# A change to a kernel

A Trainium2 kernel in raw Bass. Each change is traced through the code before it is run; then its result is given, and at the end why.

## The inputs

From the reference program:

~~~python
D_MODEL = 1024
BATCH = 1
SEQ = 1024
DEPTH = 1
HEAD_DIM = 64
CONV_WIDTH = D_MODEL // 2
CONV_K = 3
N_Q_HEADS = (D_MODEL // 2) // HEAD_DIM
N_KV_HEADS = 2
Q_PER_KV = N_Q_HEADS // N_KV_HEADS
ATTN_WIDTH = N_Q_HEADS * HEAD_DIM
KV_WIDTH = N_KV_HEADS * HEAD_DIM
MIX_WIDTH = CONV_WIDTH + ATTN_WIDTH
IN_WIDTH = 3 * CONV_WIDTH + ATTN_WIDTH + 2 * KV_WIDTH
WINDOW = 128
BLOCK = 128
N_BUCKETS = 32
MAX_DISTANCE = 128
N_EXPERTS = 32
TOP_K = 4
D_FF = D_MODEL
SWIGLU_LIMIT = 7.0
SWIGLU_ALPHA = 1.702
MOE_BLOCK = 128
EPS = 1e-5
kernel_name = "hymba_conv_swa_sink_t5_moe_block"
_drawn_inputs = setup_inputs
def setup_inputs(seed: int = 0) -> dict:
    key = jax.random.key(seed)
    ks = jax.random.split(key, 20)
    f32 = jnp.float32
    nrm = lambda k, shape, s: jax.random.normal(k, shape, f32) * s
    return {
        "x": nrm(ks[0], (BATCH, SEQ, D_MODEL), 1.0),
        "norm_mix": 1.0 + nrm(ks[1], (DEPTH, D_MODEL), 0.02),
        "w_in": nrm(ks[2], (DEPTH, D_MODEL, IN_WIDTH), D_MODEL ** -0.5),
        "b_in": nrm(ks[3], (DEPTH, IN_WIDTH), 0.02),
        "conv_w": nrm(ks[4], (DEPTH, CONV_K, CONV_WIDTH), CONV_K ** -0.5),
        "q_norm": 1.0 + nrm(ks[5], (DEPTH, HEAD_DIM), 0.02),
        "k_norm": 1.0 + nrm(ks[6], (DEPTH, HEAD_DIM), 0.02),
        "sinks": nrm(ks[7], (DEPTH, N_Q_HEADS), 1.0),
        "rel_bias": nrm(ks[8], (N_BUCKETS, N_Q_HEADS), 0.1),
        "out_norm_conv": 1.0 + nrm(ks[9], (DEPTH, CONV_WIDTH), 0.02),
        "out_norm_attn": 1.0 + nrm(ks[10], (DEPTH, ATTN_WIDTH), 0.02),
        "w_out": nrm(ks[11], (DEPTH, MIX_WIDTH, D_MODEL), MIX_WIDTH ** -0.5),
        "b_out": nrm(ks[12], (DEPTH, D_MODEL), 0.02),
        "norm_ffn": 1.0 + nrm(ks[13], (DEPTH, D_MODEL), 0.02),
        "w_router": nrm(ks[14], (DEPTH, D_MODEL, N_EXPERTS), D_MODEL ** -0.5),
        "b_router": nrm(ks[15], (DEPTH, N_EXPERTS), 0.01),
        "w1": nrm(ks[16], (DEPTH, N_EXPERTS, D_MODEL, 2 * D_FF), D_MODEL ** -0.5),
        "b1": nrm(ks[17], (DEPTH, N_EXPERTS, 2 * D_FF), 0.02),
        "w2": nrm(ks[18], (DEPTH, N_EXPERTS, D_FF, D_MODEL), D_FF ** -0.5),
        "b2": nrm(ks[19], (DEPTH, N_EXPERTS, D_MODEL), 0.02),
    }
def setup_inputs(seed=0):
    import zlib
    import numpy as np
    out = dict(_drawn_inputs(seed))
    spreads = {}
    factors = {'sinks': 5.325, 'b1': 6.852, 'b2': 7.921}
    for name, (base, spread) in spreads.items():
        noise = np.random.default_rng([zlib.crc32(name.encode()), seed]).standard_normal(out[name].shape)
        drawn = base * np.exp(spread * noise) if base else spread * noise
        out[name] = __import__('jax').numpy.asarray(drawn.astype(out[name].dtype))
    for name, factor in factors.items():
        out[name] = (out[name] * factor).astype(out[name].dtype)
    return out
~~~

## The kernel

This version passes the check below. Parts that the changes do not touch are left out, as marked.

~~~python
from contextlib import ExitStack
import numpy as np
import concourse.bass as bass
from concourse import mybir
ALU = mybir.AluOpType
ACT = mybir.ActivationFunctionType
F32 = mybir.dt.float32
BF16 = mybir.dt.bfloat16
I32 = mybir.dt.int32
U32 = mybir.dt.uint32
AX_X = mybir.AxisListType.X
P = 128
D = 1024
S = 1024
NB = S // P
KD = D // P
# ... lines 17 to 31 left out
ALPHA = 1.702
EPS = 1e-5
MASKED = -1e30
CAP = 256
SIZE_STEP = 8
SIZES = tuple(range(P, 209, SIZE_STEP)) + (CAP,)
TILE = 32
TILES = 3
SLIM = TILES * TILE
PIECES = 12
P1 = 8
LOADS = PIECES // 2
PW = 256
LW = 2 * PW
# ... lines 46 to 51 stand in the diff
C_MASK = C_HOT + REL_W
C_W = C_MASK + REL_W
def constants():
    c = np.zeros((P, C_W), np.float32)
    p = np.arange(P)
    c[:, C_ID:C_ID + P] = np.eye(P)
    c[:, C_TRI:C_TRI + P] = p[:, None] < p[None, :]
    c[:, C_IOTA:C_IOTA + CAP] = np.arange(CAP)
    c[:, C_ONES:C_ONES + P] = 1.0
    c[:, C_E:C_E + NE] = np.arange(NE)
    c[:, C_PART] = p
    c[:, C_STACK:C_STACK + NE] = p[:, None] % NE == np.arange(NE)
    tok = p[:, None] + P * np.arange(NB)[None, :]
    c[:, C_TOK:C_TOK + NB] = tok // 32
# ... lines 66 to 75 left out
    def __init__(self, sem, unit=1, credit=0):
        self.sem, self.unit, self.credit = sem, unit, credit
# ... lines 78 to 81 left out
    def __init__(self, sem, per, credit=0):
        self.sem, self.per, self.credit, self.unit = sem, per, credit * per, 1
# ... lines 84 to 87 left out
        self.sem, self.per, self.n = sem, per, 0
# ... lines 89 to 99 left out
def mixer(nc, x_rows, out_rows, h2_rows, rel_rows, norm_mix, w_in, b_in, conv_w, q_norm, k_norm, sinks,
          rel_bias, out_norm_conv, out_norm_attn, w_out, b_out, norm_ffn, w_router, b_router, const,
          cst, tri_b, ones_b, picked, gates, before, token, limits, marks):
    ident = cst[:, C_ID:C_ID + P]
    with ExitStack() as ctx:
        def sb(name, shape, dt=F32):
            return ctx.enter_context(nc.sbuf_tensor(name, shape, dt))
        def ps(name, shape):
            return ctx.enter_context(nc.psum_tensor(name, shape, F32))
        all_sems = []
        def sem(name):
            all_sems.append(ctx.enter_context(nc.semaphore(name)))
            return all_sems[-1]
        credited = []
        def event(name, unit=1, credit=0):
            e = Event(sem(name), unit, credit)
            if credit:
                credited.append(e)
            return e
        w_in_sb = sb("w_in_sb", [P, KD, IN_W])
        w_out_sb = sb("w_out_sb", [P, KD, D])
        w_router_sb = sb("w_router_sb", [P, KD, NE])
        norm_ffn_row = sb("norm_ffn_row", [P, D])
# ... lines 123 to 131 left out
        b_out_row = sb("b_out_row", [P, D])
# ... lines 133 to 140 left out
        x_in = sb("x_in", [P, D])
        x_res = sb("x_res", [P, D])
        xn = sb("xn", [P, D])
# ... lines 144 to 162 left out
        x1 = sb("x1", [P, D])
        h2 = sb("h2", [P, D])
# ... lines 165 to 207 left out
        cleared = sem("buffers_cleared")
# ... lines 209 to 215 left out
        bias_loaded = sem("bias_loaded")
# ... lines 217 to 303 left out
        late = [
            (b_out_row[:], b_out[0].partition_broadcast(P)),
            (norm_ffn_row[:], norm_ffn[0].partition_broadcast(P)),
            (b_router_row[:], b_router[0].partition_broadcast(P)),
# ... lines 308 to 310 left out
        def wait(eng, e, t):
            eng.wait_ge(e.sem, e.of(t))
        @block.sync
        def _(sp):
            w_rows = w_in[0].rearrange("(k p) n -> p k n", p=P)
            sp.dma_start(x_in[:], x_rows[0:P, :]).then_inc(x_loaded.sem, 16)
            sp.dma_start(cst[:], const[:, 0:C_HOT]).then_inc(cst_loaded, 16)
            for dst, src in early:
                sp.dma_start(dst, src).then_inc(early_loaded, 16)
# ... lines 320 to 326 left out
            sp.dma_start(b_qkv_row[:], b_in[0, QKV0:IN_W].partition_broadcast(P)).then_inc(qkv_b_loaded, 16)
            sp.dma_start(sink_row[:], sinks[0].partition_broadcast(P)).then_inc(sink_loaded, 16)
# ... lines 329 to 337 left out
            for dst, src in late:
                sp.dma_start(dst, src).then_inc(late_loaded, 16)
# ... lines 340 to 342 left out
            def load_residual(t):
                wait(sp, x1_ready, t - 1)
                sp.dma_start(x_res[:], x_rows[bass.ds(t * P, P), :]).then_inc(res_loaded.sem, 16)
            with sp.Fori(1, NB - 1) as t:
                load_residual(t - 1)
                load_block(t, x_rows[bass.ds((t + 1) * P, P), :])
# ... lines 349 to 351 left out
        def _(pool):
            for e in credited:
                pool.sem_inc(e.sem, e.unit * e.credit)
            nc.gpsimd.memset(minus_half[:], -0.5).then_inc(cleared, 1)
            nc.gpsimd.memset(before[:, 0, :], 0.0).then_inc(cleared, 1)
            nc.gpsimd.memset(v_keys[:], 0.0).then_inc(cleared, 1)
            nc.gpsimd.memset(kT[:], 0.0).then_inc(cleared, 1)
            nc.gpsimd.memset(conv_x[:], 0.0).then_inc(cleared, 1)
            pool.wait_ge(cleared, 5)
            def rsqrt(mean, t, src, dst, done):
                wait(pool, mean, t)
                nc.gpsimd.tensor_tensor(dst, src, minus_half[:, 0:src.shape[1]], ALU.pow).then_inc(done.sem, 1)
# ... lines 364 to 367 left out
            pool.wait_ge(bias_loaded, 16)
            ones_row = cst[:, C_ONES:C_ONES + P].unsqueeze(1).broadcast_to([P, NH, P])
# ... lines 370 to 382 left out
            def one_block(t, more, first=False):
# ... lines 384 to 388 left out
                if first:
                    wait(pool, biased[1], t)
                    pool.wait_ge(bias_masked, 1)
                    nc.gpsimd.tensor_tensor(bias_all[:, :, 0:P], bias_prev[:],
                                            cst[:, C_ONES:C_ONES + P].unsqueeze(1).broadcast_to([P, NH, P]),
# ... lines 394 to 411 left out
            with pool.Fori(1, NB - 1) as t:
# ... lines 413 to 415 left out
        def _(act):
# ... lines 417 to 419 left out
            def norm_x(n):
                wait(act, x_rstd, n)
                nc.scalar.activation(xn[:], x_in[:], ACT.Copy, scale=rstd_x).then_inc(x_normed.sem, 1)
            def scale_hT(n):
                wait(act, hT_raw, n - 1)
                for k in range(KD):
                    last = nc.scalar.activation(hT[:, k, :], hT[:, k, :], ACT.Copy, scale=norm_mix_col[:, k:k + 1])
# ... lines 427 to 447 left out
            for dst, src in rows:
                act.dma_start(dst, src).then_inc(rows_loaded, 16)
# ... lines 450 to 454 left out
            nc.scalar.activation(q_scale_col[:], q_norm_col, ACT.Copy, scale=HD ** -0.5).then_inc(scale_made, 1)
            act.wait_ge(rel_stored, 16)
            act.wait_ge(cleared, 5)
            slanted = bass.AP(tensor=rel_rows.tensor, offset=0, ap=[[1, P], [REL_W, NH], [1, 2 * P]])
            act.dma_start(bias_all[:], slanted).then_inc(bias_loaded, 16)
            square_qk(0)
            act.wait_ge(scale_made, 1)
            act.wait_ge(cleared, 5)
            def one_block(t, more):
# ... lines 464 to 469 left out
                nc.scalar.activation(kT[:, :, 1, :], ps_s[:, 512:512 + 2 * P].rearrange("p (v k) -> p v k", v=2),
                                     ACT.Copy, scale=k_norm_col)
                nc.scalar.activation(qT[:, :, ::-1], ps_s[:, 0:512].rearrange("p (h q) -> p h q", h=NH // 2),
                                     ACT.Copy, scale=q_scale_col[:]).then_inc(qT_ready.sem, 1)
# ... lines 474 to 480 left out
                for s in range(HALF, NH):
                    last = nc.scalar.activation(probs[:, s, 0:P], probs[:, s, 0:P], ACT.Copy, scale=rdenom[:, s:s + 1])
# ... lines 483 to 493 left out
                act.dma_start(out_rows[bass.ds(t * P, P), :], x1[:]).then_inc(stored.sem, 16)
                wait(act, h2_ready, t)
                act.dma_start(h2_rows[bass.ds(t * P, P), :], h2[:]).then_inc(stored.sem, 16)
# ... lines 497 to 507 left out
            with act.Fori(0, NB - 1) as t:
# ... lines 509 to 512 left out
        def _(dve):
            def mean(ss, ms, width):
                return nc.vector.tensor_scalar(ms, ss, 1.0 / width, EPS, ALU.mult, ALU.add)
            def x_to_mean(n):
                wait(dve, x_squared, n)
                mean(ss_x, ms_x, D).then_inc(x_mean.sem, 1)
# ... lines 519 to 622 left out
            dve.wait_ge(cleared, 5)
# ... lines 624 to 642 left out
            nc.vector.tensor_copy(tri_b[:], cst[:, C_TRI:C_TRI + P])
            nc.vector.tensor_scalar(keys_in[:, 1, :], cst[:, C_IOTA:C_IOTA + P], cst[:, C_PART:C_PART + 1], P - 0.5,
# ... lines 645 to 648 left out
            nc.vector.tensor_copy(ones_b[:], cst[:, C_ONES:C_ONES + P])
            nc.vector.scalar_tensor_tensor(out=token[:], in0=cst[:, C_TOK:C_TOK + NB], scalar=32.0,
                                           in1=cst[:, C_TOK + NB:C_TOK + 2 * NB], op0=ALU.mult, op1=ALU.add)
            nc.vector.tensor_scalar(limits[:, 0, :], cst[:, C_IOTA:C_IOTA + len(SIZES) - 1], float(SIZE_STEP), float(SIZES[0]),
                                    ALU.mult, ALU.add)
            nc.vector.tensor_scalar(marks[:, 0:len(SIZES)], cst[:, C_IOTA:C_IOTA + len(SIZES)], float(P),
                                    float(P * (2 - len(SIZES)) - P // 2), ALU.mult, ALU.add)
            nc.vector.tensor_copy(marks[:, len(SIZES):], cst[:, C_IOTA:C_IOTA + 1])
            def one_block(t, more, first=False):
# ... lines 658 to 718 left out
                then_wait(t, nc.vector.scalar_tensor_tensor(out=x1[:], in0=ps_s[:, 0:D], scalar=rstd_ca[:, 0:1],
                                                            in1=x_res[:], op0=ALU.mult, op1=ALU.add))
                wait(dve, attn_mixed, t)
                nc.vector.scalar_tensor_tensor(out=x1[:], in0=ps_s[:, D:2 * D], scalar=rstd_ca[:, 1:2],
                                               in1=x1[:], op0=ALU.mult, op1=ALU.add).then_inc(x1_ready.sem, 1)
                wait(dve, x1_squared, t)
                mean(ss_f, ms_f, D).then_inc(f_mean.sem, 1)
# ... lines 726 to 740 left out
                then_wait(t, nc.vector.tensor_tensor(
                    hot[:], cst[:, C_E:C_E + NE].unsqueeze(1).broadcast_to([P, TOP_K, NE]),
                    best_f[:, 0:TOP_K].unsqueeze(2).broadcast_to([P, TOP_K, NE]), ALU.is_equal))
                then_wait(t, nc.vector.tensor_reduce(picked[:, bass.ds(t, 1), :].rearrange("p o e -> p (o e)"),
                                                     hot[:].rearrange("p k e -> p e k"), AX_X, ALU.max))
                nc.vector.tensor_tensor(before[:, bass.ds(t + 1, 1), :].rearrange("p o e -> p (o e)"),
                                        before[:, bass.ds(t, 1), :].rearrange("p o e -> p (o e)"),
                                        picked[:, bass.ds(t, 1), :].rearrange("p o e -> p (o e)"), ALU.add)
# ... lines 749 to 753 left out
                nc.vector.tensor_reduce(gates[:, bass.ds(t, 1), :].rearrange("p o e -> p (o e)"),
# ... lines 755 to 757 left out
            with dve.Fori(1, NB - 1) as t:
# ... lines 759 to 761 left out
        def _(pe):
# ... lines 763 to 819 left out
            def sum_squares(t, joined, ss, i, done):
                wait(pe, joined, t)
                pe.matmul(ps_kv[:, 2 * P + i:2 * P + i + 1], ss[:], cst[:, C_ONES:C_ONES + 1],
# ... lines 823 to 827 left out
            pe.wait_ge(cleared, 5)
# ... lines 829 to 843 left out
            def one_block(t, more):
# ... lines 845 to 881 left out
                for n in range(2):
                    for k in range(CC):
                        last = pe.matmul(ps_s[:, D + n * 512:D + (n + 1) * 512], attnT[:, k, :],
# ... lines 885 to 888 left out
                else:
                    hold_clock(4, cst)
# ... lines 891 to 904 left out
                last = pe.matmul(ps_route, route_parts[:], cst[:, C_STACK:C_STACK + NE], start=True, stop=True)
                last.then_inc(routed.sem, 1)
            with pe.Fori(0, NB - 1) as t:
                one_block(t, True)
            one_block(NB - 1, False)
            hold_clock(3, cst)
def experts(nc, h2_rows, out_rows, w1, b1, w2, b2, cst, tri_b, ones_b, picked, gates, before, token, limits, marks):
    ident = cst[:, C_ID:C_ID + P]
    ones = cst[:, C_ONES:C_ONES + P]
# ... lines 914 to 921 left out
    with ExitStack() as ctx:
        def sb(name, shape, dt=F32):
            return ctx.enter_context(nc.sbuf_tensor(name, shape, dt))
        def ps(name, shape):
            return ctx.enter_context(nc.psum_tensor(name, shape, F32))
        def sem(name):
            return ctx.enter_context(nc.semaphore(name))
        credited = []
        def event(name, unit=1, credit=0):
            e = Event(sem(name), unit, credit)
            if credit:
                credited.append(e)
            return e
        def wait(eng, e, t):
            eng.wait_ge(e.sem, e.of(t))
        w_slot = sb("w_slot", [P, LOADS, KD, 2 * PW])
        b1T = sb("b1T", [P, 2 * P1, NE])
        b2T = sb("b2T", [P, KD, NE])
        b1_cur = sb("b1_cur", [P, 2 * P1])
# ... lines 941 to 946 stand in the diff
        base_row = sb("base_row", [P, P])
        job_row = sb("job_row", [1, 2 * P], I32)
        jobs = sb("jobs", [1, 3], I32)
        iota_b = sb("iota_b", [P, CAP], BF16)
        place_cur = sb("place_cur", [P, NB])
        match = sb("match", [P, NB, CAP], BF16)
        entry = sb("entry", [P, NB, 5], BF16)
        list_sb = sb("list_sb", [P, 2, 5])
        gate_next = sb("gate_next", [P, 2])
        idx_next = sb("idx_next", [P, 2], I32)
        gate_held = sb("gate_held", [P, 2])
        idx_held = sb("idx_held", [P, 2], I32)
        gate_cur = sb("gate_cur", [P, 2])
        idx_cur = sb("idx_cur", [P, 2], I32)
        x_got = sb("x_got", [P, 2, D])
# ... lines 962 to 968 left out
        b2_rows = yT[:].rearrange("p m n -> p (m n)")[:, 0:D]
        y_rows = sb("y_rows", [P, 2, D])
# ... lines 971 to 1021 left out
        x_turned = [event(f"x_rows_turned{i}") for i in range(4)]
        xT_read = sem("first_rows_read")
        xT_ready = event("xT_ready")
        w_loaded = [event(f"w_loaded{i}", 16) for i in range(LOADS)]
        unit_done = [event(f"unit_done{p}", 1, 1) for p in range(PIECES)]
        unit_read = [event(f"unit_read{p}", 1, 1) for p in range(PIECES)]
        b1_ready = event("b1_ready")
        list_held = event("list_held")
        cur_ready = event("cur_ready")
        b2_ready = event("b2_ready")
        glu_ready = [event(f"glu_ready{p}") for p in range(P1)]
        sig_ready = [event(f"sig_ready{p}") for p in range(P1)]
        scaled = [event(f"scaled{p}") for p in range(P1)]
        act_ready = [event(f"act_ready{p}") for p in range(P1)]
# ... lines 1036 to 1043 stand in the diff
        hid_read = [event(f"hid_read{c}", 1, 1) for c in range(W1_LOADS)]
        out_read = [event(f"out_read{m}", 1, 1) for m in range(2)]
        min_ready = [event(f"min_ready{c}") for c in range(W1_LOADS)]
        sigmoid_ready = [event(f"sigmoid_ready{c}") for c in range(W1_LOADS)]
        gated_ready = [event(f"gated_ready{c}") for c in range(W1_LOADS)]
        rows_ready = [event(f"rows_ready{c}") for c in range(W1_LOADS)]
        actT_ready = [event(f"actT_ready{c}") for c in range(W1_LOADS)]
        def rounds(name, per, credit=0):
            e = Rounds(sem(name), per, credit)
            if credit:
# ... lines 1054 to 1061 stand in the diff
        slim_clip = rounds("slim_clip_ready", TILES)
        slim_sig = rounds("slim_sigmoid_ready", TILES)
        slim_gated = rounds("slim_gated", TILES)
        slim_rows = rounds("slim_rows_ready", TILES)
        slim_turned = rounds("slim_rows_turned", TILES)
        slim_actT = rounds("slim_actT_ready", TILES)
        slim_out = rounds("slim_out_done", TILES - 1)
        slim_out_read = rounds("slim_out_read", TILES, 1)
        slim_b2 = event("slim_b2_gated")
        pool_moved = Event(sem("pool_moved"), 32, 1)
        rows_moved = Event(sem("rows_moved"), 16, 1)
        carried = [event(f"carried{i}", 1, 1) for i in range(2)]
        TABLES = 6
        block = ctx.enter_context(nc.Block())
        def job_loop(eng):
# ... lines 1077 to 1079 left out
            return eng.Fori(0, n)
        def job_counts(eng):
# ... lines 1082 to 1084 left out
            slim_jobs = eng.value_load(jobs[0:1, 2:3], min_val=0, max_val=most_jobs)
            narrow_jobs = eng.value_load(jobs[0:1, 1:2], min_val=0, max_val=most_jobs)
            full = eng.value_load(ends[0:1, len(SIZES):COLUMNS], min_val=0, max_val=most_jobs)
            return wide, slim_jobs, narrow_jobs, full
        def wait_round(eng, e, jobs_done, t):
            eng.wait_ge(e.sem, e.of(jobs_done * e.per, t))
        def turn_squares(out, rows, tokens):
            for c in range(P // Q):
                last = nc.vector.transpose(out[c * Q:(c + 1) * Q, :, tokens],
                                           rows.rearrange("p (k c j) -> p k c j", c=P // Q, j=Q)[:, :, c, :])
            return last
        def expert_of(eng, q):
            return eng.value_load(job_row[0:1, bass.ds(q, 1)], min_val=0, max_val=NE - 1)
        def size_at(q):
            return job_row[0:1, bass.ds(q + P, 1)]
        def size_of(eng, q):
            return eng.value_load(size_at(q), min_val=0, max_val=last_size)
        @block.sync
        def _(sp):
            def load_pieces(i, e):
# ... lines 1105 to 1110 stand in the diff
            with sp.If(wide > 0):
                with sp.Fori(0, wide) as q:
                    e = expert_of(sp, q)
# ... lines 1114 to 1157 stand in the diff
            pool.dma_start(y_rows[0:NE, 1, :], b1[0, :, D:2 * D]).then_inc(rows_moved.sem, 16)
            pool.dma_start(b2_rows[0:NE, :], b2[0]).then_inc(pool_moved.sem, 16)
            for e in credited:
                pool.sem_inc(e.sem, e.unit * e.credit)
            for e in credited_rounds:
                pool.sem_inc(e.sem, e.credit)
            for i in range(DIGITS):
                nc.gpsimd.memset(digits[:, i:i + 1], float(1 << BITS * i)).then_inc(digits_made, 1)
            nc.gpsimd.memset(carrier[:], 0.0).then_inc(carrier_cleared, 1)
            nc.gpsimd.memset(x_got[:], 0.0).then_inc(buffers, 1)
            pool.wait_ge(carrier_cleared, 1)
            def second_block(size, move):
                (small, a), (middle, b), (_, c) = second_rows
                with pool.If(size > small):
                    with pool.If(size > middle):
# ... lines 1173 to 1181 left out
            def get(done, i, n):
                nc.gpsimd.indirect_dma_start(
                    out=x_got[0:n, i, :], out_offset=None, in_=h2_rows,
                    in_offset=bass.IndirectOffsetOnAxis(ap=idx_next[0:n, i:i + 1], axis=0)).then_inc(done.sem, 16)
# ... lines 1186 to 1188 left out
            def scatter(t):
                def put(i, n):
                    nc.gpsimd.indirect_dma_start(
                        out=out_rows, out_offset=bass.IndirectOffsetOnAxis(ap=idx_cur[0:n, i:i + 1], axis=0),
# ... lines 1193 to 1199 left out
            wide, slim_jobs, narrow_jobs, full = job_counts(pool)
            with pool.If(wide > 0):
                with pool.Fori(0, wide) as q:
# ... lines 1203 to 1210 left out
            with pool.If(slim_jobs > 0):
                with pool.Fori(0, slim_jobs) as s:
# ... lines 1213 to 1218 left out
                    wait(pool, out_read[1], s)
                    carry_wait(q, 1)
                    nc.gpsimd.indirect_dma_start(
                        out=out_rows, out_offset=bass.IndirectOffsetOnAxis(ap=idx_cur[0:SLIM, 0:1], axis=0),
                        in_=y_rows[0:SLIM, 0, :], in_offset=None, compute_op=ALU.add).then_inc(rows_moved.sem, 16)
            with pool.If(narrow_jobs > 0):
                with pool.Fori(0, narrow_jobs) as t:
# ... lines 1226 to 1230 left out
                    wait(pool, rows_moved, t + slim_jobs - 1)
                    wait(pool, out_read[1], t + slim_jobs)
                    carry_wait(q, 1)
                    nc.gpsimd.indirect_dma_start(
                        out=out_rows, out_offset=bass.IndirectOffsetOnAxis(ap=idx_cur[:, 0:1], axis=0),
# ... lines 1236 to 1238 left out
            wait(pool, rows_moved, narrow_jobs + slim_jobs - 1)
        @block.scalar
        def _(act):
            nc.scalar.copy(gate_parts[:, :, 0, :], gates[:]).then_inc(parts_cast[0], 1)
            nc.scalar.copy(iota_b[:], cst[:, C_IOTA:C_IOTA + CAP]).then_inc(counters_copied, 1)
            act.wait_ge(parts_left[0], 1)
            nc.scalar.copy(gate_parts[:, :, 1, :], other[:]).then_inc(parts_cast[1], 1)
            nc.scalar.copy(entry[:, :, 0], cst[:, C_TOK:C_TOK + NB]).then_inc(counters_copied, 1)
            nc.scalar.copy(entry[:, :, 1], cst[:, C_TOK + NB:C_TOK + 2 * NB]).then_inc(counters_copied, 1)
            for bank in ps_flat:
                nc.scalar.activation(bank, cst[:, 0:2 * CAP], ACT.Copy, scale=0.0).then_inc(units_cleared, 1)
            act.wait_ge(parts_left[1], 1)
            nc.scalar.copy(gate_parts[:, :, 2, :], gates[:]).then_inc(parts_cast[2], 1)
            act.wait_ge(biases_turned, 1)
            turned = ps_flat[0].rearrange("p (j u e) -> p j u e", u=2, e=NE)
            b1_units = b1T[:].rearrange("p (j u) e -> p j u e", u=2)
            nc.scalar.copy(b1_units[:, :, 0, :], turned[:, :, 0, :]).then_inc(biases_read, 1)
            nc.scalar.activation(b1_units[:, :, 1, :], turned[:, :, 1, :], ACT.Identity,
                                 bias=cst[:, C_ONES:C_ONES + 1]).then_inc(biases_read, 1)
# ... lines 1258 to 1263 stand in the diff
            def wide_job(q):
                e = expert_of(act, q)
                wait(act, unit_read[PIECES - 1], q - 1)
                nc.scalar.copy(b2_cur[:], b2T[:, :, bass.ds(e, 1)].rearrange("p m o -> p (m o)")).then_inc(b2_ready.sem, 1)
                for p in range(P1):
                    wait(act, glu_ready[p], q)
                    nc.scalar.activation(sig[:, p % 3, :], glu[:, p % 3, :], ACT.Sigmoid,
                                         scale=ALPHA).then_inc(sig_ready[p].sem, 1)
                wait(act, b2_ready, q)
                for p in range(P1, PIECES):
                    wait(act, unit_done[p], q)
                    for u in range(2):
                        m = 2 * (p - P1) + u
                        last = nc.scalar.activation(yT[:, m, :], ps_unit[p % RING][:, u, :], ACT.Identity,
                                                    bias=b2_cur[:, m:m + 1])
                    last.then_inc(unit_read[p].sem, 1)
                wait(act, y_turned, q)
                for h in range(2):
                    last = nc.scalar.activation(y_rows[:, h, :], y_rows[:, h, :], ACT.Copy, scale=gate_cur[:, h:h + 1])
                last.then_inc(y_gated.sem, 1)
            def narrow_job(t, q):
                for c in range(W1_LOADS):
                    wait(act, min_ready[c], t)
                    nc.scalar.activation(sig[:, c % 2, :], glu[:, c % 2, :], ACT.Sigmoid,
# ... lines 1288 to 1294 stand in the diff
            with act.If(wide > 0):
                with act.Fori(0, wide) as q:
                    wide_job(q)
            def slim_sigmoid(s, t):
                wait_round(act, slim_min, s, t)
                nc.scalar.activation(sig[:, t, :], glu[:, t, :], ACT.Sigmoid, scale=ALPHA).then_inc(slim_sig.sem, 1)
            def slim_read_act(s, t):
                wait_round(act, slim_turned, s, t)
                nc.scalar.copy(act_T[:].rearrange("p (g r) n -> p r g n", r=2)[:, :, :, t * TILE:(t + 1) * TILE],
                               ps_act[:, 0:2, :].rearrange("p r (g n) -> p r g n", g=W1_LOADS)).then_inc(slim_actT.sem, 1)
            def slim_read_out(s, q, t):
                if t < TILES - 1:
                    wait_round(act, slim_out, s, t)
                else:
                    wait(act, w_used[LOADS - 1], q)
                for g in range(W1_LOADS):
                    last = nc.scalar.copy(y_rows[t * TILE:(t + 1) * TILE, 0, g * PW:(g + 1) * PW],
                                          ps_flat[TILES + t][g * TILE:(g + 1) * TILE, 0:PW])
                last.then_inc(slim_out_read.sem, 1)
            with act.If(slim_jobs > 0):
                with act.Fori(0, slim_jobs) as s:
                    q = s + wide
                    slim_sigmoid(s, 0)
                    slim_sigmoid(s, 1)
                    slim_read_act(s, 0)
# ... lines 1320 to 1326 stand in the diff
                    slim_read_out(s, q, 0)
                    slim_read_out(s, q, 1)
                    slim_read_out(s, q, 2)
            with act.If(narrow_jobs > 0):
                with act.Fori(0, narrow_jobs) as t:
                    narrow_job(t, t + full)
        @block.vector
        def _(dve):
            v = nc.vector
            def then_wait(ins):
                rstep.did(ins)
                dve.wait_ge(rstep.sem, rstep.n)
            def match_tokens(t, e, base):
                v.tensor_scalar(place_cur[:], place[:, :, e].rearrange("p b o -> p (b o)"),
# ... lines 1341 to 1356 left out
            job = cst[:, C_PART:C_PART + 1]
            one_row = cst[:, C_ONES:C_ONES + P]
# ... lines 1359 to 1373 left out
            then_wait(v.scalar_tensor_tensor(out=junk_e[:, 2, :], in0=cst[:, C_E:C_E + NE], scalar=ended[:], in1=counts[:],
# ... lines 1375 to 1379 left out
            then_wait(v.scalar_tensor_tensor(out=slim[:], in0=first[:], scalar=float(SLIM), in1=held[:], op0=ALU.add,
# ... lines 1381 to 1405 left out
            v.tensor_scalar(order[:], cst[:, C_IOTA:C_IOTA + P], order_rank[:], None, ALU.is_equal).then_inc(order_ready, 1)
# ... lines 1407 to 1419 left out
            match_tokens(0, bass.ds(first_expert, 1), base_row[:, 0:1])
# ... lines 1421 to 1432 left out
            def turn_x(t, squares):
                for a in range(squares):
                    last = turn_squares(xT, x_got[a % 4 * Q:(a % 4 + 1) * Q, a // 4, :], slice(a * Q, (a + 1) * Q))
                last.then_inc(xT_ready.sem, 1)
            def turn_y(q, squares):
                wait(dve, unit_read[PIECES - 1], q)
                for a in range(squares):
                    rows = y_rows[a % 4 * Q:(a % 4 + 1) * Q, a // 4, :].rearrange("p (m c j) -> p m c j", c=P // Q, j=Q)
                    for c in range(P // Q):
                        last = v.transpose(rows[:, :, c, :], yT[c * Q:(c + 1) * Q, :, a * Q:(a + 1) * Q])
                last.then_inc(y_turned.sem, 1)
            read_list(0)
            match_tokens(1, bass.ds(expert_of(dve, 1), 1), base_row[:, 1:2])
# ... lines 1446 to 1451 left out
            def wide_job(q, squares):
                e = expert_of(dve, q)
                e_next = expert_of(dve, q + 2)
                v.tensor_copy(b1_cur[:], b1T[:, :, bass.ds(e, 1)].rearrange("p m o -> p (m o)")).then_inc(b1_ready.sem, 1)
                wait(dve, b1_ready, q)
                for p in range(P1):
                    if p >= 1:
                        finish(q, p - 1, squares * Q)
                    clip(q, p, squares * Q)
# ... lines 1461 to 1466 left out
                finish(q, P1 - 1, squares * Q)
# ... lines 1468 to 1473 left out
                match_tokens(q + 2, bass.ds(e_next, 1), base_row[:, bass.ds(q + 2, 1)])
                turn_y(q, squares)
            def match_narrow(t, e, base):
                v.tensor_scalar(place_cur[:], place[:, :, e].rearrange("p b o -> p (b o)"),
                                base, None, ALU.subtract).then_inc(place_taken.sem, 1)
                v.tensor_copy(entry[:, :, 2:5], gate_parts[:, :, :, e].rearrange("p b g o -> p b (g o)"))
                wait(dve, place_taken, t)
                for b in range(NB):
                    last = v.tensor_scalar(match[:, b, 0:P], iota_b[:, 0:P], place_cur[:, b:b + 1], None, ALU.is_equal)
                last.then_inc(matched.sem, 1)
            def read_narrow_list(t):
                wait(dve, listed, t)
                v.tensor_copy(list_sb[:, 0, :], ps_list[:, 0:5]).then_inc(list_read.sem, 1)
                wait(dve, list_read, t)
# ... lines 1488 to 1496 stand in the diff
                wait(dve, hid_read[c], t if c < W1_LOADS - 1 else t + slim_jobs)
                pairs = hid[:, c % 2, :].rearrange("p (f u) -> p f u", u=2)
                v.tensor_scalar(glu[:, c % 2, :], pairs[:, :, 0], LIMIT, None, ALU.min).then_inc(min_ready[c].sem, 1)
                v.tensor_scalar(lin[:, c % 2, :], pairs[:, :, 1], LIMIT, -LIMIT, ALU.min,
                                ALU.max).then_inc(hid_biased[c].sem, 1)
            def finish_rows(t, c):
                wait(dve, hid_biased[c], t)
                wait(dve, sigmoid_ready[c], t)
                v.tensor_tensor(sig[:, c % 2, :], sig[:, c % 2, :], glu[:, c % 2, :],
                                ALU.mult).then_inc(gated_ready[c].sem, 1)
                wait(dve, gated_ready[c], t)
                v.scalar_tensor_tensor(out=act_rows[:, c % 2 * PW:(c % 2 + 1) * PW], in0=lin[:, c % 2, :], scalar=1.0,
                                       in1=sig[:, c % 2, :], op0=ALU.add, op1=ALU.mult).then_inc(rows_ready[c].sem, 1)
            def turn_act(t, c):
                wait(dve, rows_ready[c], t)
                for a in range(P // Q):
                    last = turn_squares(act_T[:, 2 * c:2 * c + 2, :], act_rows[a * Q:(a + 1) * Q, c % 2 * PW:(c % 2 + 1) * PW],
                                        slice(a * Q, (a + 1) * Q))
                last.then_inc(actT_ready[c].sem, 1)
            def narrow_job(t, q):
                e_next = expert_of(dve, q + 2)
                for c in range(W1_LOADS):
# ... lines 1519 to 1522 left out
                    if c == 1:
                        wait(dve, gate_summed, q)
                        wait(dve, pool_moved, wide - 1)
                        wait(dve, rows_moved, t + slim_jobs - 1)
# ... lines 1527 to 1531 left out
                turn_x(q + 1, P // Q)
                wait(dve, b2_gated, t)
                for m in range(2):
                    cols = slice(m * LW, (m + 1) * LW)
                    wait(dve, w_used[W1_LOADS + m], q)
                    v.scalar_tensor_tensor(out=y_rows[:, 0, cols], in0=ps_out[m], scalar=gate_cur[:, 0:1],
                                           in1=b2_row[:, cols], op0=ALU.mult, op1=ALU.add).then_inc(out_read[m].sem, 1)
                match_narrow(q + 2, bass.ds(e_next, 1), base_row[:, bass.ds(q + 2, 1)])
            wide, slim_jobs, narrow_jobs, full = job_counts(dve)
            most_wide = dve.value_load(ends[0:1, last_size - 1 - small:last_size - small], min_val=0, max_val=most_jobs)
            with dve.If(most_wide > 0):
                with dve.Fori(0, most_wide) as q:
                    wide_job(q, CAP // Q)
            with dve.If(most_wide < wide):
                with dve.Fori(most_wide, wide) as q:
# ... lines 1547 to 1553 stand in the diff
                    wait(dve, w_used[W1_LOADS - 1], q)
                last = v.tensor_tensor(hid[:, t % 2, :], ps_flat[t], b1_row[:, 0:LW], ALU.add)
                if t < TILES - 1:
                    last.then_inc(round_read.sem, 1)
                    wait_round(dve, round_read, s, t)
                else:
                    last.then_inc(hid_read[W1_LOADS - 1].sem, 1)
                    wait(dve, hid_read[W1_LOADS - 1], s)
                pairs = hid[:, t % 2, :].rearrange("p (f u) -> p f u", u=2)
                v.tensor_scalar(glu[:, t, :], pairs[:, :, 0], LIMIT, None, ALU.min).then_inc(slim_min.sem, 1)
                v.tensor_scalar(lin[:, t, :], pairs[:, :, 1], LIMIT, -LIMIT, ALU.min, ALU.max).then_inc(slim_clip.sem, 1)
            def slim_finish_round(s, t):
                wait_round(dve, slim_clip, s, t)
                wait_round(dve, slim_sig, s, t)
# ... lines 1568 to 1573 left out
            with dve.If(slim_jobs > 0):
                with dve.Fori(0, slim_jobs) as s:
# ... lines 1576 to 1590 left out
                    turn_x(q + 1, P // Q)
                    match_narrow(q + 2, bass.ds(e_next, 1), base_row[:, bass.ds(q + 2, 1)])
                    wait(dve, slim_b2, s)
                    wait_round(dve, slim_out_read, s, TILES - 1)
                    v.scalar_tensor_tensor(out=y_rows[0:SLIM, 0, :], in0=y_rows[0:SLIM, 0, :], scalar=gate_cur[0:SLIM, 0:1],
                                           in1=b2_row[0:SLIM, :], op0=ALU.mult, op1=ALU.add).then_inc(out_read[1].sem, 1)
            with dve.If(narrow_jobs > 0):
                with dve.Fori(0, narrow_jobs) as t:
                    narrow_job(t, t + full)
        @block.tensor
        def _(pe):
# ... lines 1602 to 1642 left out
            def first_layer(t, q, c):
# ... lines 1644 to 1647 left out
                if c < TILES - 1:
                    wait_round(pe, round_read, slim_jobs - 1, c)
                elif c < TILES:
                    wait(pe, hid_read[W1_LOADS - 1], slim_jobs - 1)
                else:
                    wait_round(pe, slim_out_read, slim_jobs - 1, c - TILES)
                wait(pe, hid_read[c], t - 1 if c < W1_LOADS - 1 else t + slim_jobs - 1)
# ... lines 1655 to 1657 left out
            def second_layer(t, q, m, ks):
                for k in ks:
                    if k == 0:
                        wait(pe, w_loaded[W1_LOADS + m], q)
                        wait(pe, unit_read[RING + W1_LOADS + m], wide - 1)
                        wait_round(pe, slim_out_read, slim_jobs - 1, W1_LOADS + m - TILES)
                        wait(pe, out_read[m], t - 1 if m == 0 else t + slim_jobs - 1)
# ... lines 1665 to 1693 left out
            def run_size(v, lo, hi, skip_hint, next_is_there):
# ... lines 1695 to 1699 left out
                with nc.body(jobs_of_size, valid_engines=[mybir.EngineType.PE]):
                    if isinstance(lo, int):
                        first_rows()
                    else:
                        with pe.If(lo < 1):
                            first_rows()
                    with pe.Fori(lo, hi) as q:
# ... lines 1707 to 1723 left out
            def hold_clock(n):
                for _ in range(n):
                    pe.matmul(ps_act[:].rearrange("p k q -> p (k q)"), ident, cst[:, 0:512], start=True, stop=True)
# ... lines 1727 to 1756 left out
            slim_jobs = pe.value_load(jobs[0:1, 2:3], min_val=0, max_val=most_jobs)
            hold_clock(2)
            narrow_jobs = pe.value_load(jobs[0:1, 1:2], min_val=0, max_val=most_jobs)
# ... lines 1760 to 1767 left out
            def slim_first(t, k):
                i, f = k // 2, k % 2
                for g in range(W1_LOADS):
                    w = w_slot[:, i, :, :].rearrange("p (k c) f -> p k (c f)", k=2)[:, f, g * LW:(g + 1) * LW]
                    last = pe.matmul(ps_flat[t][g * TILE:(g + 1) * TILE, :], xT[:, k, t * TILE:(t + 1) * TILE], w,
                                     start=(k == 0), stop=(k == KD - 1), tile_position=(0, g * TILE))
                return last
            def slim_second(s, q, t, ks):
# ... lines 1776 to 1779 left out
                for k in ks:
# ... lines 1781 to 1783 left out
                    for g in range(W1_LOADS):
                        w = w_slot[:, i, :, :].rearrange("p (k c) f -> p k (c f)", k=4)[:, f, g * PW:(g + 1) * PW]
                        last = pe.matmul(ps_flat[TILES + t][g * TILE:(g + 1) * TILE, 0:PW], act_T[:, k, t * TILE:(t + 1) * TILE], w,
                                         start=(k == 0), stop=(k == KD - 1), tile_position=(0, g * TILE))
# ... lines 1788 to 1799 left out
            def slim_job(s, q):
                wait(pe, xT_ready, q)
                for k in range(KD - 2):
                    if k % 2 == 0:
                        wait(pe, w_loaded[k // 2], q)
                    for t in range(TILES):
                        if k == 0:
# ... lines 1807 to 1809 left out
                            else:
                                wait(pe, hid_read[W1_LOADS - 1], s - 1)
# ... lines 1812 to 1831 left out
            with pe.If(slim_jobs > 0):
                with pe.If(wide < 1):
                    first_rows()
                with pe.Fori(0, slim_jobs) as s:
                    slim_job(s, s + wide)
            full = wide + slim_jobs
            with pe.If(narrow_jobs > 0):
                with pe.If(full < 1):
                    first_rows()
                with pe.Fori(0, narrow_jobs) as t:
                    narrow_job(t, t + full)
def program(nc, x, norm_mix, w_in, b_in, conv_w, q_norm, k_norm, sinks, rel_bias, out_norm_conv,
            out_norm_attn, w_out, b_out, norm_ffn, w_router, b_router, w1, b1, w2, b2, const, out):
    x_rows = x.rearrange("o s d -> (o s) d")
    out_rows = out.rearrange("o s d -> (o s) d")
    h2_rows = nc.dram_tensor("h2_rows", (S, D), F32, kind="Internal").ap()
    rel_rows = nc.dram_tensor("rel_rows", (NH, REL_W), F32, kind="Internal").ap()
    with ExitStack() as ctx:
        cst = ctx.enter_context(nc.sbuf_tensor("cst", [P, C_HOT], F32))
# ... lines 1851 to 1854 left out
        before = ctx.enter_context(nc.sbuf_tensor("before", [P, NB + 1, NE], BF16))
# ... lines 1856 to 1858 left out
        mixer(nc, x_rows, out_rows, h2_rows, rel_rows, norm_mix, w_in, b_in, conv_w, q_norm, k_norm, sinks,
              rel_bias, out_norm_conv, out_norm_attn, w_out, b_out, norm_ffn, w_router, b_router, const,
              cst, tri_b, ones_b, picked, gates, before, token, limits, marks)
        experts(nc, h2_rows, out_rows, w1, b1, w2, b2, cst, tri_b, ones_b, picked, gates, before, token, limits, marks)
_INS = ["x", "norm_mix", "w_in", "b_in", "conv_w", "q_norm", "k_norm", "sinks", "rel_bias", "out_norm_conv",
        "out_norm_attn", "w_out", "b_out", "norm_ffn", "w_router", "b_router", "w1", "b1", "w2", "b2"]
def kernel(**inputs):
# ... lines 1866 to 1878 left out
    args.append(nc.dram_tensor("out_dram", (1, S, D), F32, kind="ExternalOutput").ap())
# ... lines 1880 to 1882 left out
~~~

## The check

Each version is built for the chip and then run in the instruction-level simulator with its race detector on. The run must end, and the outputs must be finite and agree with the reference within bounds. A version can fail by a data race, a semaphore race, a deadlock, NaN or inf, wrong values, a read of memory that it has not written, or a refusal by the build. The simulator fills memory that was never written with NaN and refuses most reads of bytes that still belong to an earlier tile.

## Change 1, to the kernel above

~~~diff
--- before.py
+++ after.py
@@ -46,6 +46,7 @@
 W1_LOADS = P1 // 2
 Q = 32
 RING = 6
+BIAS_LOADS = 5
 REL_W = 384
 C_ID, C_TRI, C_IOTA, C_ONES, C_E, C_PART, C_TOK, C_HOT = 0, 128, 256, 512, 640, 672, 673, 721
 C_STACK = 689
@@ -941,6 +942,9 @@
         b2_cur = sb("b2_cur", [P, KD])
         b1_row = sb("b1_row", [P, 2 * D])
         b2_row = sb("b2_row", [P, D])
+        b1_in = sb("b1_in", [P, 2 * D])
+        b2_in = sb("b2_in", [P, D])
+        bias_seen = sb("bias_seen", [P, 1])
         hid = sb("hid", [P, 2, LW])
         place = sb("place", [P, NB, NE])
         gate_parts = sb("gate_parts", [P, NB, 3, NE], BF16)
@@ -1036,8 +1040,9 @@
         y_turned = event("y_turned")
         y_gated = event("y_gated")
         w_used = [unit_done[2 * i + 1] for i in range(LOADS)]
-        b1_loaded = event("b1_loaded", 16)
-        b2_loaded = event("b2_loaded", 16)
+        bias_loaded = event("expert_biases_loaded", 16 * BIAS_LOADS)
+        bias_spread = event("expert_biases_spread", 1, 1)
+        bias_cleared = sem("expert_biases_cleared")
         hid_biased = [event(f"hid_biased{c}") for c in range(W1_LOADS)]
         b2_gated = event("b2_gated")
         last_turned = event("last_chunk_turned")
@@ -1054,8 +1059,6 @@
                 credited_rounds.append(e)
             return e
         credited_rounds = []
-        b1_spread = event("b1_spread", 64)
-        b2_spread = event("b2_spread", 16)
         round_done = rounds("round_done", TILES - 1)
         round_read = rounds("round_read", TILES - 1, 1)
         slim_min = rounds("slim_min_ready", TILES)
@@ -1105,6 +1108,12 @@
                 w, first = (w1, 2 * i * PW) if 2 * i < P1 else (w2, (2 * i - P1) * PW)
                 src = w[0, e, :, first:first + 2 * PW].rearrange("o (k p) f -> p (o k) f", p=P)
                 sp.dma_start(w_slot[:, i, :, :], src).then_inc(w_loaded[i].sem, 16)
+            def load_biases(j, e, first_bias, n):
+                wait(sp, bias_spread, j - 1)
+                for g in range(P // Q):
+                    sp.dma_start(b1_in[g * Q:g * Q + 1, 0:n], first_bias(g)).then_inc(bias_loaded.sem, 16)
+                src = b2[0, bass.ds(e, 1), :].rearrange("o f -> (o f)").partition_broadcast(P // Q)
+                sp.dma_start(b2_in[0:P:Q, :], src).then_inc(bias_loaded.sem, 16)
             sp.wait_ge(pool_moved.sem, 32)
             sp.wait_ge(rows_moved.sem, 16)
             wide, slim_jobs, narrow_jobs, full = job_counts(sp)
@@ -1114,44 +1123,29 @@
                     for i in range(LOADS):
                         wait(sp, w_used[i], q - 1)
                         load_pieces(i, bass.ds(e, 1))
+            sp.wait_ge(bias_cleared, 6)
             with sp.If(slim_jobs > 0):
                 with sp.Fori(0, slim_jobs) as s:
                     q = s + wide
                     e = expert_of(sp, q)
+                    load_biases(s, e, lambda g: b1[0, bass.ds(e, 1), g * LW:(g + 1) * LW], LW)
                     for i in range(W1_LOADS):
                         wait(sp, w_used[i], q - 1)
                         src = w1[0, bass.ds(e, 1), 2 * i * P:2 * (i + 1) * P, :].rearrange("o (k p) f -> p (o k) f", p=P)
                         sp.dma_start(w_slot[:, i, :, :].rearrange("p (k c) f -> p k (c f)", k=2), src).then_inc(w_loaded[i].sem, 16)
-                    wait(sp, hid_read[W1_LOADS - 1], s - 1)
-                    for g in range(W1_LOADS):
-                        src = b1[0, bass.ds(e, 1), g * LW:(g + 1) * LW].rearrange("o f -> (o f)")
-                        sp.dma_start(b1_row[g * TILE:(g + 1) * TILE, 0:LW], src.partition_broadcast(TILE)).then_inc(b1_spread.sem, 16)
                     for i in range(2):
                         wait(sp, w_used[W1_LOADS + i], q - 1)
                         src = w2[0, bass.ds(e, 1), 4 * i * P:4 * (i + 1) * P, :].rearrange("o (k p) f -> p (o k) f", p=P)
                         sp.dma_start(w_slot[:, W1_LOADS + i, :, :].rearrange("p (k c) f -> p k (c f)", k=4),
                                      src).then_inc(w_loaded[W1_LOADS + i].sem, 16)
-                    wait(sp, out_read[1], s - 1)
-                    src = b2[0, bass.ds(e, 1), :].rearrange("o f -> (o f)")
-                    sp.dma_start(b2_row[0:SLIM, :], src.partition_broadcast(SLIM)).then_inc(b2_spread.sem, 16)
             with sp.If(narrow_jobs > 0):
-                def load_narrow(t, first_bias_behind):
+                with sp.Fori(0, narrow_jobs) as t:
                     q = t + full
                     e = expert_of(sp, q)
+                    load_biases(t + slim_jobs, e, lambda g: b1[0, bass.ds(e, 1), :], 2 * D)
                     for i in range(LOADS):
                         wait(sp, w_used[i], q - 1)
                         load_pieces(i, bass.ds(e, 1))
-                        if i == first_bias_behind:
-                            wait(sp, hid_read[W1_LOADS - 1], t + slim_jobs - 1)
-                            src = b1[0, bass.ds(e, 1), :].rearrange("o f -> (o f)")
-                            sp.dma_start(b1_row[:], src.partition_broadcast(P)).then_inc(b1_loaded.sem, 16)
-                    wait(sp, out_read[1], t + slim_jobs - 1)
-                    src = b2[0, bass.ds(e, 1), :].rearrange("o f -> (o f)")
-                    sp.dma_start(b2_row[:], src.partition_broadcast(P)).then_inc(b2_loaded.sem, 16)
-                load_narrow(0, 0)
-                with sp.If(narrow_jobs > 1):
-                    with sp.Fori(1, narrow_jobs) as t:
-                        load_narrow(t, W1_LOADS - 1)
         @block.gpsimd
         def _(pool):
             pool.dma_start(y_rows[0:NE, 0, :], b1[0, :, 0:D]).then_inc(pool_moved.sem, 16)
@@ -1258,6 +1252,9 @@
             nc.scalar.copy(b2T[:], ps_flat[1][:, 0:KD * NE].rearrange(
                 "p (m e) -> p m e", e=NE)).then_inc(biases_read, 1)
             act.wait_ge(biases_read, 3)
+            for i in range(6):
+                cleared = b1_in[:, i * 512:(i + 1) * 512] if i < 4 else b2_in[:, (i - 4) * 512:(i - 3) * 512]
+                nc.scalar.activation(cleared, cst[:, 0:512], ACT.Copy, scale=0.0).then_inc(bias_cleared, 1)
             for i in (0, 2):
                 wait(act, x_turned[i], 0)
                 nc.scalar.copy(xT[:, 2 * i:2 * i + 2, :], ps_x[i][:]).then_inc(xT_read, 1)
@@ -1288,7 +1285,7 @@
                                          scale=ALPHA).then_inc(sigmoid_ready[c].sem, 1)
                 wait(act, last_turned, t)
                 nc.scalar.copy(act_T[:, KD - 2:KD, 0:P], ps_act[:, 0:2, :]).then_inc(actT_ready[W1_LOADS - 1].sem, 1)
-                wait(act, b2_loaded, t)
+                wait(act, bias_spread, t + slim_jobs)
                 wait(act, cur_ready, q)
                 nc.scalar.activation(b2_row[:], b2_row[:], ACT.Copy, scale=gate_cur[:, 0:1]).then_inc(b2_gated.sem, 1)
             wide, slim_jobs, narrow_jobs, full = job_counts(act)
@@ -1320,7 +1317,7 @@
                     slim_sigmoid(s, 2)
                     slim_read_act(s, 1)
                     slim_read_act(s, 2)
-                    wait(act, b2_spread, s)
+                    wait(act, bias_spread, s)
                     wait(act, cur_ready, q)
                     nc.scalar.activation(b2_row[0:SLIM, :], b2_row[0:SLIM, :], ACT.Copy,
                                          scale=gate_cur[0:SLIM, 0:1]).then_inc(slim_b2.sem, 1)
@@ -1488,9 +1485,15 @@
                 v.scalar_tensor_tensor(out=idx_next[:, 0:1], in0=list_sb[:, 0, 0:1], scalar=32.0, in1=list_sb[:, 0, 1:2],
                                        op0=ALU.mult, op1=ALU.add).then_inc(idx_ready.sem, 1)
                 v.tensor_reduce(gate_next[:, 0:1], list_sb[:, 0, 2:5], AX_X, ALU.add).then_inc(gate_summed.sem, 1)
+            def spread_biases(j, n):
+                wait(dve, bias_loaded, j)
+                v.tensor_copy(bias_seen[:], b2_in[:, 0:1])
+                v.stream_shuffle(b1_row[:, 0:n], b1_in[:, 0:n], [0] * Q)
+                v.stream_shuffle(b2_row[:], b2_in[:], [0] * Q).then_inc(bias_spread.sem, 1)
+                wait(dve, bias_spread, j)
             def clip_rows(t, q, c):
                 if c == 0:
-                    wait(dve, b1_loaded, t)
+                    spread_biases(t + slim_jobs, 2 * D)
                 wait(dve, w_used[c], q)
                 v.tensor_tensor(hid[:, c % 2, :], ps_hid[c], b1_row[:, c * LW:(c + 1) * LW],
                                 ALU.add).then_inc(hid_read[c].sem, 1)
@@ -1547,7 +1550,7 @@
                     wide_job(q, P // Q + 1)
             def slim_clip_round(s, q, t):
                 if t == 0:
-                    wait(dve, b1_spread, s)
+                    spread_biases(s, LW)
                 if t < TILES - 1:
                     wait_round(dve, round_done, s, t)
                 else:
~~~

### Trace

1. Hunks in order.
 - `BIAS_LOADS = 5` is new.
 - `b1_in [P, 2*D]`, `b2_in [P, D]` and `bias_seen [P, 1]` are new SBUF tensors.
 - `b1_loaded`, `b2_loaded`, `b1_spread` and `b2_spread` go. `bias_loaded` (unit 80), `bias_spread` (unit 1, credit 1) and `bias_cleared` come.
 - SP gains `load_biases`, a wait `bias_cleared >= 6`, and bias loads at the head of each slim and narrow job. The broadcast loads into `b1_row` and `b2_row` go, with their waits on `hid_read[3]` and `out_read[1]`. The split first narrow job becomes one loop.
 - ACT gains six clears of the staging rows. Its two b2 waits become `bias_spread`.
 - DVE gains `spread_biases`, called in `clip_rows` at c == 0 and `slim_clip_round` at t == 0.

2. Space. Growth is 8192 + 4096 bytes plus the small tensor, per partition. The largest printed tensor, `w_slot`, is 6·8·512·4 = 98304 bytes. `x_got` and `y_rows` are 8192 each, `b1_row` 8192, `b2_row` 4096, `hid` 4096 and `match` 4096. Some declarations are left out, so a total cannot be formed, but the printed ones lie far below the roughly 208 KiB usable. Semaphores fall by one.

3. Semaphore arithmetic for the load. The loop `for g in range(P // Q)` makes 4 DMAs of +16, and `b2_in` one more: 5·16 = 80, which is `16 * BIAS_LOADS`. For j = 0 DVE needs 80, for j = 1 160, for j = 5 480. Can DMAs of job j+1 fill the count of job j? SP waits for `bias_spread` of j before issuing them, and DVE raises that only after its own wait for 80·(j+1) has passed. The Trainium skill's DMA page warns of two transfers sharing a semaphore; here the wait demands the sum of all five issued, so no partial count passes.

4. The credit. `Event.of` is left out; other events use `t - 1` with credit 1 in the same form. At j = 0 SP waits on index -1, met by the Pool's `pool.sem_inc(e.sem, e.unit * e.credit)`, since `event()` appends to `credited`. Can DVE's first increment precede the Pool's credit and make the wait ambiguous? DVE's increment needs `bias_loaded` at 80, which needs SP past the credit wait. ACT's wait for index 0 needs credit plus one spread. One chain orders them all.

5. Bytes under the shuffle. Each load fills partitions 0, 32, 64 and 96 only, while `stream_shuffle` takes all 128 partitions as input. Who wrote the other 124? ACT clears `b1_in` in four chunks of 512 (0 to 2048) and `b2_in` in two (0 to 1024), over all partitions, scale 0.0 on finite `cst[:, 0:512]`, inside its 721 columns. The increments number six and SP waits for 6 before the first bias DMA. DVE's read follows those DMAs through `bias_loaded`, so the clears are also before the read. Neither clear nor DMA is left unordered.

6. Values. The mask `[0] * Q` gives every partition of a 32-partition quadrant the value of its partition 0.
 - Slim: partition 32g holds `b1[e, g*512:(g+1)*512]`. The matmul groups write `ps_flat[t][g*TILE:(g+1)*TILE, :]` with TILE 32, so partitions 32g to 32g+31 of `b1_row[:, 0:512]` need exactly group g. This equals the removed load.
 - Narrow: all four rows hold the whole 2048-wide b1 row, so `b1_row` is broadcast over 128.
 - b2: four copies by `partition_broadcast(4)`; `b2_row` full. ACT and DVE use 0:96 in slim and all in narrow.
 Does a slim job's narrow write leave stale columns 512 to 2047 in `b1_in`? The narrow load rewrites 0:2D on all four source partitions.

7. Shapes and legality. `b1[0, bass.ds(e, 1), ...]` is `[1, n]`, matching `b1_in[32g:32g+1, 0:n]`. `b2_in[0:P:Q, :]` is 4 partitions, step 32 in dim 0, against `[4, 1024]`; the DMA page's restriction is on non-leading dims that step partitions, and here only dim 0 does. The shuffle is fp32 SBUF to SBUF on the Vector engine, which the skill lists at 1×; broadcasting inside a quadrant needs no cross-quadrant route.

8. Removed waits: overwriting `b1_row`. SP formerly held off for `hid_read[3]` of the previous job. The reader is DVE's `tensor_tensor(hid, ps, b1_row, ADD)`; the writer is now also DVE, later in the same strict FIFO queue. In slim, each such add is followed by a wait on its own `round_read` or `hid_read`. In narrow, DVE passes `hid_read[3]` through the clip's wait for the last chunk. So those reads are finished before the next spread.

9. Overwriting `b2_row`. The previous job has two users: ACT's in-place multiply and DVE's final add. DVE waits `slim_b2` or `b2_gated` before its add, so ACT is finished before the following spread. DVE's add precedes the shuffle in its own queue, with `match_narrow` (narrow) between; only a write after a read on one in-order engine remains. At the slim to narrow transition the same order holds, the last slim job having waited `slim_b2`.

10. Reuse of staging. SP overwrites `b1_in` after `bias_spread`, raised by the second shuffle only. Can the first shuffle still be reading? The PSUM page calls VectorE's queue strict FIFO, and an engine-attached increment fires on completion of the later instruction. The copy to `bias_seen` likewise comes earlier. `wait(dve, bias_spread, j)` then makes the shuffled rows visible to the adds, closing the same-engine read-after-write the Vector page warns about. `bias_seen` has no reader.

11. Progress. SP for job j waits for spread j-1 before loading weights j. Spread j-1 sits in DVE's job j-1, and its own wait needs only bias load j-1, issued before weights j-1. For j = 0 no spread is needed; for the first narrow job, j = slim_jobs, SP needs the last slim spread. No wait there points forward to weights j. The `bias_cleared` wait stands outside both Ifs, and ACT's clears precede its job loops. ACT's b2 wait comes after sigmoids that already depend on the spread. No cycle appears.

12. Index check in the dynamic loops. ACT uses `t + slim_jobs` and DVE `spread_biases(t + slim_jobs, 2 * D)`; both functions bind `slim_jobs` from `job_counts` before the job is called. With 3 slim jobs, narrow t = 0 gives j = 3 and needs 320, matching SP's fourth load.

13. Weighing. Nothing found leads to a failure. The riskiest access is the shuffle over partitions that no DMA writes; `sp.wait_ge(bias_cleared, 6)` with the six ACT clears covers it. Remaining doubt is the builder's acceptance of the partition-stepped DMA target and the shuffle. The forecast is a pass.

Verdict before the run: it passes the check (chance of passing: 83 in 100).

### Result

The version failed with a data race.

~~~text
RaceCondition: Single-core race (core 0)
WRITE(b2_row) without proper synchronization with prior op READ(b2_row) which is DVE instruction #2650, but this WRITE is only synchronized with DVE instructions through #2640.
Prior Instruction I-2995 : DVE TensorScalarPtr wait:S[slim_out_read]>=R[DVE_tmp_2992] out=[dt.float32@y_rows_set:[[2048, 96], [1, 1024]]] in=[dt.float32@y_rows_set:[[2048, 96], [1, 1024]], dt.float32@gate_cur_set:[[2, 96], [1, 1]], dt.float32@b2_row_set:[[1024, 96], [1, 1024]]] op0=AluOpType.mult reverse0=False op1=AluOpType.add reverse1=False apply_transpose=False is_tensor_scalar_addr=False is_scalar_tensor_tensor=True is_tensor_tensor_scan=False negate_second_output=False  update:S[out_read1]++1
Current Instruction I-3033 : DVE StreamShuffle out=[dt.float32@b2_row_set:[[1024, 128], [1, 1024]]] in=[dt.float32@b2_in_set:[[1024, 128], [1, 1024]]] mask=(0, 0, 0, 0, 0, 0, 0, 0, 0, 0, 0, 0, 0, 0, 0, 0, 0, 0, 0, 0, 0, 0, 0, 0, 0, 0, 0, 0, 0, 0, 0, 0)  update:S[expert_biases_spread]++1
~~~

## Trying a fix

The message pairs the DVE add of a slim job, instruction #2650, which reads `b2_row` on 96 partitions and raises `out_read1`, with the second shuffle of a later job's `spread_biases`, which writes `b2_row` on 128 partitions. That write is synchronized with DVE only through #2640. Change 1 moved the writer to DVE and removed SP's waits for `out_read[1]`, here `wait(sp, out_read[1], t + slim_jobs - 1)`; step 9 named the pair but took queue order as enough. No wait on that add's completion stands before the shuffle. A narrow job's final add has the same gap. The repair supplies a wait for job j - 1's `out_read[1]` before the spread. One line in `spread_biases` serves slim, narrow and the transition. `b1_row` needs none: each add is followed by a wait on its own count.

~~~diff
--- before.py
+++ after.py
@@ -1488,4 +1488,5 @@
             def spread_biases(j, n):
                 wait(dve, bias_loaded, j)
+                wait(dve, out_read[1], j - 1)
                 v.tensor_copy(bias_seen[:], b2_in[:, 0:1])
                 v.stream_shuffle(b1_row[:, 0:n], b1_in[:, 0:n], [0] * Q)
~~~

Each slim and narrow job raises `out_read[1]` once, so index j - 1 counts the add of the preceding job; for j = 0 the credit of one meets it. The awaited add precedes the wait in DVE's queue and needs nothing from spread j, so no cycle arises. ACT's wait on `bias_spread` places its `y_rows` writes behind the earlier add, with or without this line. What remains is another ordering that the removed SP waits gave through left-out lines. Chance of passing: 87 in 100.

The patched version passed the check.

The run confirms that a wait for the earlier job's `out_read[1]` clears the message; the patched version was not run on a chip. The patch cures the fault that the checker reports. It was needed for the second shuffle alone, and standing at the head it also holds the copy and the `b1_row` shuffle. "A narrow job's final add has the same gap" is false: `match_narrow` follows that add, and its `wait(dve, place_taken, t)` covers it.

## Why change 1 failed

The message's rule decides: even on one engine, the overwrite must be synchronized with the read. Before the change, SP's wait for `out_read[1]` stood ahead of each load that overwrote `b2_row`.

Harm on a chip is not settled. The Trainium skill's PSUM page calls VectorE's queue strict FIFO; its VectorE page measures stale same-engine reads after writes, but no overwrite of a pending read.

The trace in hindsight. Step 9 went wrong. It closed the right pair with "only a write after a read on one in-order engine remains", then said "At the slim to narrow transition the same order holds".

Two printed things argued against that. The code puts a semaphore wait between many dependent DVE instructions, and the removed SP code waited for `out_read[1]` before touching `b2_row`. `slim_b2`, which the step cites, orders ACT's multiply before the add, not the add before the shuffle.

The order is also not the same. The narrow job calls `match_narrow` after its add, so the `place_taken` wait there follows the add. The slim job calls it before, and in that job no printed wait follows the add; the next spread's `bias_loaded` wait does not cover it, since SP had waited only for the previous `bias_spread`.

Step 8's `b1_row` reads do have later waits, so its result stands. Step 13 named the wrong riskiest access.

To carry over. When a DMA write into a buffer becomes a compute write on the engine that also reads it, carry over each removed wait on the reader's semaphore, unless another wait of that engine between the read and the write already covers the read, as for `b1_row`, or an explicit drain of that engine stands there: this checker wants the old read known complete before the new write even on one engine.
